# A change to a kernel

A Trainium2 kernel in raw Bass. Each change is traced through the code before it is run; then its result is given, and at the end why.

## The inputs

From the reference program:

~~~python
D_MODEL = 2048
BATCH = 1
SEQ = 512
DEPTH = 1
GRID_W = 64
CTX_LEN = 256
MLA_HEADS = 6
MLA_NOPE = 128
MLA_ROPE = 64
MLA_V = 128
MLA_Q_LORA = 512
MLA_KV_LORA = 256
ML_HEADS = 4
ML_DH = 192
ML_CHUNK = 64
ML_CONV = 3
NA_HEADS = 4
NA_DH = 128
NA_KR = 8
NA_KC = 16
D_FF = 256 * ((8 * D_MODEL // 3 + 255) // 256)
FFN_CONV = 3
ROPE_BASE = 10000.0
EPS = 1e-6
Q_BLOCK = 128
N_MOD = 6
MLA_W = MLA_HEADS * MLA_V
ML_W = ML_HEADS * ML_DH
NA_W = NA_HEADS * NA_DH
D_MIX = MLA_W + ML_W + NA_W
IN_SIZES = (MLA_Q_LORA, MLA_KV_LORA, MLA_ROPE, ML_W, ML_W, ML_W, ML_W, 2 * ML_HEADS, 2 * ML_HEADS, NA_W, NA_W, NA_W)
D_IN = sum(IN_SIZES)
IN_OFFSETS = tuple(sum(IN_SIZES[:i + 1]) for i in range(len(IN_SIZES) - 1))
kernel_name = 'hybrid_mla_mlstm_natten_convffn_dit'
_drawn_inputs = setup_inputs
def setup_inputs(seed: int = 0) -> dict:
    key = jax.random.key(seed)
    ks = jax.random.split(key, 25)
    f32 = jnp.float32
    L = DEPTH
    def nrm(i, shape, scale):
        return jax.random.normal(ks[i], shape, f32) * scale
    return {
        'x': nrm(0, (BATCH, SEQ, D_MODEL), 1.0),
        'c': nrm(1, (BATCH, D_MODEL), 1.0),
        'ctx': nrm(2, (BATCH, CTX_LEN, D_MODEL), 1.0),
        'c_ctx': nrm(3, (D_MODEL,), 1.0),
        'ada_w': nrm(4, (L, D_MODEL, N_MOD * D_MODEL), 0.5 * D_MODEL ** -0.5),
        'ada_b': nrm(5, (L, N_MOD * D_MODEL), 0.02),
        'norm1_g': 1.0 + nrm(6, (L, D_MODEL), 0.02),
        'norm2_g': 1.0 + nrm(7, (L, D_MODEL), 0.02),
        'w_in': nrm(8, (L, D_MODEL, D_IN), D_MODEL ** -0.5),
        'mla_q_norm': 1.0 + nrm(9, (L, MLA_Q_LORA), 0.02),
        'mla_kv_norm': 1.0 + nrm(10, (L, MLA_KV_LORA), 0.02),
        'mla_w_uq': nrm(11, (L, MLA_Q_LORA, MLA_HEADS * (MLA_NOPE + MLA_ROPE)), MLA_Q_LORA ** -0.5),
        'mla_w_uk': nrm(12, (L, MLA_KV_LORA, MLA_HEADS * MLA_NOPE), MLA_KV_LORA ** -0.5),
        'mla_w_uv': nrm(13, (L, MLA_KV_LORA, MLA_HEADS * MLA_V), MLA_KV_LORA ** -0.5),
        'ml_conv_w': nrm(14, (L, ML_CONV, 2 * ML_W), ML_CONV ** -0.5),
        'ml_conv_b': nrm(15, (L, 2 * ML_W), 0.02),
        'ml_i_bias': nrm(16, (L, 2, ML_HEADS), 0.1),
        'ml_f_bias': jnp.linspace(3.0, 6.0, ML_HEADS, dtype=f32) + nrm(17, (L, 2, ML_HEADS), 0.1),
        'na_rpb': nrm(18, (L, NA_HEADS, 2 * NA_KR - 1, 2 * NA_KC - 1), 0.1),
        'w_out': nrm(19, (L, D_MIX, D_MODEL), D_MIX ** -0.5),
        'ffn_w_up': nrm(20, (L, D_MODEL, 2 * D_FF), D_MODEL ** -0.5),
        'ffn_conv_w': nrm(21, (L, FFN_CONV, 2 * D_FF), FFN_CONV ** -0.5),
        'ffn_conv_b': nrm(22, (L, 2 * D_FF), 0.02),
        'ffn_w_down': nrm(23, (L, D_FF, D_MODEL), D_FF ** -0.5),
        'final_norm_g': 1.0 + nrm(24, (D_MODEL,), 0.02),
    }
def setup_inputs(seed=0):
    import zlib
    import numpy as np
    out = dict(_drawn_inputs(seed))
    spreads = {}
    factors = {'ctx': 3.367,
     'ada_b': 2.983,
     'norm1_g': 8.0,
     'norm2_g': 8.0,
     'mla_q_norm': 8.0,
     'mla_kv_norm': 8.0,
     'mla_w_uq': 3.843,
     'mla_w_uk': 4.146,
     'ml_conv_w': 2.955,
     'ml_conv_b': 64.0,
     'ml_i_bias': 28.896,
     'na_rpb': 8.0,
     'ffn_conv_b': 8.0,
     'final_norm_g': 8.212}
    for name, (base, spread) in spreads.items():
        noise = np.random.default_rng([zlib.crc32(name.encode()), seed]).standard_normal(out[name].shape)
        drawn = base * np.exp(spread * noise) if base else spread * noise
        out[name] = __import__('jax').numpy.asarray(drawn.astype(out[name].dtype))
    for name, factor in factors.items():
        out[name] = (out[name] * factor).astype(out[name].dtype)
    return out
~~~

## The kernel

This version passes the check below. Parts that the changes do not touch are left out, as marked.

~~~python
from contextlib import ExitStack
import concourse.bass as bass
from concourse import mybir
F32 = mybir.dt.float32
F32R = mybir.dt.float32r
ACT = mybir.ActivationFunctionType
ALU = mybir.AluOpType
AX_X = mybir.AxisListType.X
P = 128
DM, SEQ, CTX = 2048, 512, 256
TOK = SEQ + CTX
KT = DM // P
GRID_W = 64
ROWS = SEQ // GRID_W
MLA_H, NOPE, ROPE, MLA_V, Q_LORA, KV_LORA = 6, 128, 64, 128, 512, 256
# ... lines 16 to 57 left out
CONVS = [u for u, kind in enumerate(KINDS) if kind == "conv"]
VU = [u for u, kind in enumerate(KINDS) if kind == "value"]
# ... lines 60 to 68 left out
    def at(self, name, shape, offset, dt=F32):
# ... lines 70 to 80 left out
def build_program(nc, A, out):
    outer = ExitStack()
    with outer:
        def sb(name, shape, dt=F32, ctx=outer):
            return ctx.enter_context(nc.sbuf_tensor(name, shape, dt))
        def ps(name, shape, ctx):
            return ctx.enter_context(nc.psum_tensor(name, shape, F32))
        def sem(name):
            return outer.enter_context(nc.semaphore(name))
# ... lines 90 to 98 left out
        gfcol = sb("gfcol", [P, KT])
# ... lines 100 to 120 left out
        ends = stage_front(nc, A, sb, ps, front_sem, sem, proj, vtok, ones, eps, mod, bias_ada, g1col, g2col, gfcol, sc_ffn, lat)
        stage_mix(nc, A, sb, ps, sem, proj, vtok, mix, ones, eps, front, spent, ends, lat, early)
        stage_tail(nc, A, out, ground, ps, sem, ones, eps, mod, sc_ffn, gfcol, early)
def stage_front(nc, A, sb, ps, sem, pool_sem, proj, vtok, ones, eps, mod, bias_ada, g1col, g2col, gfcol, sc_ffn, lat):
# ... lines 125 to 129 left out
    with ExitStack() as ctx:
# ... lines 131 to 153 left out
        ssum, rstd = flat0[:, 0:TOK], flat0[:, TOK:2 * TOK]
# ... lines 155 to 170 left out
        rt = sem("n_root_done")
        rs = sem("n_rstd_done")
# ... lines 173 to 198 left out
        stored = [sem(f"i_stored{s}") for s in range(2)]
# ... lines 200 to 208 left out
        slot_free, done, last = [], [0, 0], [None, None]
        for e in range(NI):
# ... lines 211 to 213 left out
            else:
                done[e % 2] += 1
                last[e % 2] = (stored[e % 2], 16 * done[e % 2])
        ends += [(v_st, 16 * len(VU))] + [(stored[s], 16 * done[s]) for s in range(2)]
        with nc.Block() as block:
# ... lines 219 to 255 left out
            def _(pool):
# ... lines 257 to 261 left out
                pool.dma_start(gfcol[:, :], A["normf"]).then_inc(c_ld, 16)
# ... lines 263 to 283 left out
            def split_hi(act, u, s, i):
# ... lines 285 to 287 left out
                nc.scalar.activation(w_hi[s][:, :, :], raw[s][:, :, :], ACT.Copy).then_inc(hi_ok, 1)
            def store(act, e, slot, row, width):
                act.wait_ge(ev_ok, e + 1)
                act.dma_start(proj[bass.ds(row, P), 0:width], st[slot][:, 0:width]).then_inc(stored[slot], 16)
# ... lines 292 to 295 left out
            def take(act, u):
# ... lines 297 to 299 left out
                if KINDS[u] == "conv":
# ... lines 301 to 303 left out
                    nc.scalar.activation(st[slot][:, 0:w], pt[s][:, 0:w], ACT.Identity, bias=cw[:, c, 3:4],
                                         scale=cw[:, c, 1:2]).then_inc(mid_ok, 1)
                else:
                    nc.scalar.activation(st[slot][:, 0:w], pt[s][:, 0:w], ACT.Sigmoid if KINDS[u] == "gate" else ACT.Copy
                                         ).then_inc(ps_ok[s], 1)
            def give(act, u):
                s, slot, w = u % 2, (u + NF) % 2, width_of(u)
                if u - 1 in VU:
# ... lines 312 to 315 left out
                    nc.scalar.activation(vs[:, :, :].rearrange("p k c -> p (k c)"),
                                         px[:, 2 * (n % 2):2 * (n % 2) + 2, :].rearrange("p a c -> p (a c)")[:, 0:TOK],
                                         ACT.Copy).then_inc(vt_ok, 1)
# ... lines 319 to 327 left out
                act.dma_start(proj[row_at(u):row_at(u) + P, 0:w], st[slot][:, 0:w]).then_inc(stored[slot], 16)
            def first_out(act, e, n):
# ... lines 330 to 333 left out
                if e >= 2:
                    act.wait_ge(stored[e % 2], 16 * (e // 2))
                t = st[e % 2]
                if n < 2:
                    nc.scalar.activation(t[:, :], pt[n][:, 0:TOK], ACT.Copy).then_inc(ev_ok, 1)
                elif n < NFB:
                    nc.scalar.activation(t[:, 0:SEQ], px[:, n - 2, :], ACT.Copy).then_inc(half_ok, 1)
                    nc.scalar.activation(t[:, SEQ:TOK], pt[n - 2][:, TOK:1024], ACT.Copy).then_inc(ev_ok, 1)
                    act.wait_ge(half_ok, n - 1)
                else:
                    nc.scalar.activation(t[:, 0:SEQ], px[:, 2, :], ACT.Copy).then_inc(ev_ok, 1)
                store(act, e, e % 2, (n if n < NFB else NB) * P, TOK if n < NFB else SEQ)
            @block.scalar
            def _(act):
# ... lines 348 to 358 left out
                nc.scalar.activation(rstd[:, 0:SEQ], px[:, 0, :], ACT.Sqrt, bias=eps[:, 0:1],
                                     scale=1.0 / DM).then_inc(rt, 1)
                nc.scalar.activation(rstd[:, SEQ:TOK], px[:, 1, 0:CTX], ACT.Sqrt, bias=eps[:, 0:1],
                                     scale=1.0 / DM).then_inc(rt, 1)
                act.wait_ge(acc_ok, KT)
                for j in range(KT):
# ... lines 365 to 367 left out
                    nc.scalar.activation(st[j % 2][:, 0:2 * P], px[:, 3, 0:2 * P], ACT.Copy).then_inc(row_ok, 1)
# ... lines 369 to 371 left out
                    nc.scalar.activation(wf_hi[:, j % 3, :, :], wf[:, j % 3, :, :], ACT.Copy).then_inc(wfh, 1)
                    act.wait_ge(fl, 2 * (j + 1))
                    nc.scalar.activation(hn_hi[:, j, :], x32(j), ACT.Copy).then_inc(hh, 1)
                split_hi(act, 0, 0, 0)
                act.wait_ge(tr, KT)
                for e, n in enumerate(ORDER):
                    first_out(act, e, n)
                def ada_copy(r):
# ... lines 380 to 382 left out
                    nc.scalar.activation(rows_sb.rearrange("p (a c) -> p a c", a=2), px[:, 0:2, :],
                                         ACT.Copy).then_inc(rows_ok, 1)
                act.wait_ge(pro_mm, KT)
                split_hi(act, 1, 1, 0)
                for u in range(REST):
                    if u == REST - 1:
                        act.wait_ge(mod_ok, 2)
                        act.wait_ge(lat["q_ld"], 16)
                        for k in range(Q_LORA // P):
                            nc.scalar.activation(lat["qg"][:, k, :], lat["ql"][:, k, :], ACT.Copy, scale=lat["gq"][:, k:k + 1]
# ... lines 393 to 407 left out
            def ada_step(dve, k, g):
# ... lines 409 to 413 left out
                if isinstance(k, int) and k == 0:
                    nc.vector.tensor_scalar(acc[g], ada[g % 2], col, None, ALU.mult).then_inc(ada_ok, 1)
                else:
                    nc.vector.scalar_tensor_tensor(acc[g], ada[g % 2], col, acc[g], ALU.mult, ALU.add).then_inc(ada_ok, 1)
            @block.vector
            def _(dve):
# ... lines 420 to 426 left out
                dve.wait_ge(rt, 1)
                nc.vector.reciprocal(rstd[:, 0:SEQ], rstd[:, 0:SEQ]).then_inc(rs, 1)
                dve.wait_ge(rt, 2)
                nc.vector.reciprocal(rstd[:, SEQ:TOK], rstd[:, SEQ:TOK]).then_inc(rs, 1)
                dve.wait_ge(rs, 2)
                def normed(k):
                    nc.vector.tensor_tensor(x32(k), x32(k), rstd, ALU.mult).then_inc(xn, 1)
                normed(0)
                dve.wait_ge(c_ld, 128)
                for j in range(KT):
# ... lines 437 to 443 left out
                    nc.vector.tensor_scalar(scl[:, j, :], mod[:, KT + j, :], 1.0, g1col[:, j:j + 1], ALU.add,
                                            ALU.mult).then_inc(md, 1)
                    dve.wait_ge(md, 3 * j + 3)
                    dve.wait_ge(xn, j + 1)
                    for n, (a, b) in enumerate(((0, SEQ), (SEQ, TOK))):
                        nc.vector.tensor_scalar(x32(j, a, b), x32(j, a, b), scl[:, j, n:n + 1], mod[:, j, n:n + 1],
                                                ALU.mult, ALU.add).then_inc(fl, 1)
# ... lines 451 to 464 left out
                def outer_taps(u):
# ... lines 466 to 471 left out
                    for w in (0, 2):
                        for n, (a, b) in enumerate(spans):
                            to, frm = (slice(a + 1, b), slice(a, b - 1)) if w == 0 else (slice(a, b - 1), slice(a + 1, b))
                            y = st[slot][:, to]
                            ins = nc.vector.scalar_tensor_tensor(y, pt[s][:, frm], cw[:, c, w:w + 1], y, ALU.mult, ALU.add)
# ... lines 477 to 505 left out
                nc.vector.scalar_tensor_tensor(sc_ffn[:, :], mod[:, 4 * KT:5 * KT, 0], 1.0, g2col[:, :], ALU.add,
                                               ALU.mult).then_inc(mod_ok, 1)
# ... lines 508 to 513 left out
            def product(pe, i, s, both):
# ... lines 515 to 520 left out
                for k in range(KT):
                    for n, (w, x) in enumerate(((w_hi, hn_hi), (w_hi, hn_lo), (w_lo, hn_hi))):
# ... lines 523 to 527 left out
            def first_products(pe, k, part):
                pe.wait_ge(hl, k + 1)
                pe.wait_ge(wfl, k + 1)
                if k == 0:
                    pe.wait_ge(rt, 2)
                for e, t in tuple(enumerate(ORDER))[part]:
                    lat = pt[t][:, 0:SEQ] if t < 2 else px[:, t - 2, :]
                    for n, (w, x) in enumerate(((wf_hi, hn_hi), (wf_hi, hn_lo), (wf_lo, hn_hi))):
# ... lines 536 to 677 left out
def stage_mla(nc, A, arena, ps, sem, proj, ones, eps, ident, rqs, rows_st, front, spent, ends, ml, lat):
# ... lines 679 to 709 left out
    rt = sem("a_root_done")
    rs = sem("a_rstd_done")
# ... lines 712 to 733 left out
    with ExitStack() as c2:
# ... lines 735 to 737 left out
        with nc.Block() as block:
# ... lines 739 to 778 left out
            def _(act):
# ... lines 780 to 783 left out
                def read(j):
                    kind, n = JOBS[j]
                    act.wait_ge(up, j + 1)
                    if kind == "qn":
                        nc.scalar.activation(q_n[:, n, :], pj[j % 2][:, 0:SEQ], ACT.Copy).then_inc(ev[j % 2], 1)
                    elif kind == "kn":
                        nc.scalar.activation(k_n[:, n, :], pj[j % 2][:, 0:TOK], ACT.Copy).then_inc(ev[j % 2], 1)
                    else:
                        half = MLA_H * MLA_V // 2
                        nc.scalar.activation(v[:, n, :].rearrange("p (a c) -> p a c", a=2),
                                             pj[j % 2][:, :].rearrange("p (a c) -> p a c", a=2)[:, :, 0:half],
                                             ACT.Copy).then_inc(ev[j % 2], 1)
                for j, (kind, n) in enumerate(JOBS):
                    if j == 2:
                        act.wait_ge(ss_ok, 1)
                        nc.scalar.activation(rqs[:, :], sum_ps[0][:, 0:QT], ACT.Sqrt, bias=eps[:, 0:1],
                                             scale=1.0 / Q_LORA).then_inc(rt, 1)
                        act.wait_ge(ss_ok, 2)
                        nc.scalar.activation(rk[:, :], sum_ps[1][:, 0:TOK], ACT.Sqrt, bias=eps[:, 0:1],
                                             scale=1.0 / KV_LORA).then_inc(rt, 1)
                    if kind != "qr":
                        read(j)
                    if j == 2:
                        act.wait_ge(abs_ok, 1)
                        nc.scalar.activation(E, E, ACT.Exp, scale=-1.0).then_inc(exp_ok, 1)
# ... lines 809 to 811 left out
                    if (kind, n) == ("v", 0):
                        act.wait_ge(r_ld, 160)
                        act.wait_ge(m_ok, 1)
                        nc.scalar.activation(emr[0:4, :], M[0:4, CTX:TOK], ACT.Exp, scale=-1.0).then_inc(em_ok, 1)
                    if (kind, n) == ("v", 1):
                        nc.scalar.activation(emr[32:36, :], M[32:36, CTX:TOK][:, ::-1], ACT.Exp, scale=-1.0).then_inc(em_ok, 1)
            @block.vector
            def _(dve):
# ... lines 820 to 832 left out
                nc.vector.scalar_tensor_tensor(E, GF, -1.0, GF, ALU.mult, ALU.max).then_inc(abs_ok, 1)
                then(nc.vector.tensor_scalar(GI, GI, gb[:, 0:1], None, ALU.add))
                dve.wait_ge(rt, 1)
                nc.vector.reciprocal(rqs[:, :], rqs[:, :]).then_inc(rs, 1)
                dve.wait_ge(rs, 1)
                nc.vector.tensor_scalar(rqs[:, :], rqs[:, :], MLA_SCALE, None, ALU.mult).then_inc(rs, 1)
                dve.wait_ge(rt, 2)
                nc.vector.reciprocal(rk[:, :], rk[:, :]).then_inc(rs, 1)
                dve.wait_ge(rs, 3)
                dve.wait_ge(exp_ok, 1)
                nc.vector.tensor_scalar(U1, E, 1.0, None, ALU.add).then_inc(onep_ok, 1)
                for n in range(KK):
                    nc.vector.scalar_tensor_tensor(kl[:, n, :], kl[:, n, :], gk[:, n:n + 1], rk[:, :], ALU.mult,
                                                   ALU.mult).then_inc(nk_ok, 1)
# ... lines 847 to 849 left out
                then(nc.vector.reciprocal(M, M))
                then(nc.vector.tensor_tensor(L, L, E, ALU.mult))
                then(nc.vector.tensor_tensor(L, L, M, ALU.mult))
                then(nc.vector.scalar_tensor_tensor(E, U1, 0.0, E, ALU.is_equal, ALU.mult))
# ... lines 854 to 856 left out
                for i in range(PAIR):
                    j = MLA_H + i
                    dve.wait_ge(up, j + 1)
                    nc.vector.tensor_tensor(q_r[:, i, :], pj[j % 2][:, 0:SEQ], rope[:, 0, 0:SEQ], ALU.mult).then_inc(rp, 1)
                    nc.vector.tensor_tensor(t1[:, 0:SEQ], pj[j % 2][:, 512:512 + SEQ], rope[:, 1, 0:SEQ],
                                            ALU.mult).then_inc(ev[j % 2], 1)
# ... lines 863 to 866 left out
                nc.vector.tensor_tensor(k_r[:, :], kr[0][:, :], rope[:, 0, :], ALU.mult).then_inc(rp, 1)
                nc.vector.tensor_tensor(t1[:, :], kr[1][:, :], rope[:, 1, :], ALU.mult).then_inc(rp, 1)
# ... lines 869 to 879 left out
                then(nc.vector.tensor_tensor_scan(B, E, LS, 0.0, ALU.mult, ALU.add))
# ... lines 881 to 904 left out
            def _(pe):
                for j, (kind, n) in enumerate(JOBS):
# ... lines 907 to 955 left out
def stage_heads(nc, A, arena, ps, sem, proj, vtok, mix, ident, ones, rqs, rows_st, mla, ml, na, early):
    with ExitStack() as ctx:
        banks = ps("m_banks", [P, 8, SEQ], ctx)
        def bank(a, n=1):
# ... lines 960 to 985 left out
        with nc.Block() as block:
            @block.sync
            def _(sp):
# ... lines 989 to 1023 left out
                sp.wait_ge(one.stored[0], 16 * (MLA_H // 2))
                sp.wait_ge(one.stored[1], 16 * (MLA_H // 2))
# ... lines 1026 to 1028 left out
                sp.wait_ge(two.stored, 16 * ML_H)
# ... lines 1030 to 1089 left out
            def _(act):
                def head_out(h):
                    if h >= 2:
                        act.wait_ge(one.stored[h % 2], 16 * (h // 2))
                    nc.scalar.activation(one.o[h % 2][:, :], bank(6), ACT.Copy).then_inc(one.oe_ok, 1)
                    act.wait_ge(one.oe_ok, h + 1)
                    act.dma_start(mix[h * P:(h + 1) * P, :], one.o[h % 2][:, :]).then_inc(one.stored[h % 2], 16)
# ... lines 1097 to 1100 left out
                for n in range(2):
                    act.wait_ge(one.stored[n], 16 * (MLA_H // 2))
                def head_high(h):
                    if h == 0:
                        act.wait_ge(two.hg_ok, 2 * ML_H)
                    nc.scalar.activation(x_hi[:, LOADED + h, :], bank(2), ACT.Copy).then_inc(three.oe_ok, 1)
                def after(u):
                    if u == 10:
                        act.wait_ge(early["w_ld"], 16)
                        nc.scalar.activation(w_hi[:, :, :], w_raw[:, :, :], ACT.Copy).then_inc(early["hi_ok"], 1)
                    if u >= 11:
                        for k in range(3 * (u - 11), min(3 * (u - 11) + 3, LOADED)):
# ... lines 1113 to 1116 left out
                            nc.scalar.activation(x_hi[:, k, :], x_raw[:, k, :], ACT.Copy).then_inc(early["mh_ok"], 1)
# ... lines 1118 to 1120 left out
def softmax(nc, arena, at, sem, tag, heads, score, v, scale, bias, ident, lag, s_ps, t_ps, o_ps):
# ... lines 1122 to 1125 left out
    pn = [arena.at(f"{tag}_normed{n}", [P, TOK], at + 3072 * n) for n in range(lag)]
# ... lines 1127 to 1129 left out
    mx, nm, rsum, rinv = (arena.at(f"{tag}_{n}", [P, UNITS], at + 96 * i) for i, n in enumerate(("max", "negmax", "sum", "inv")))
# ... lines 1131 to 1148 left out
    f.stored = None if bias else [sem(f"{tag}_stored{n}") for n in range(2)]
    def tensor(pe, drain=None, after=None, ready=None):
# ... lines 1151 to 1159 left out
        for u in range(UNITS + lag):
# ... lines 1161 to 1170 left out
            if u >= lag:
# ... lines 1172 to 1176 left out
                for k in range(KEYT):
                    mm = nc.tensor.transpose(t_ps[:, k * P:(k + 1) * P], pn[w % lag][:, k * P:(k + 1) * P], ident[:, :])
# ... lines 1179 to 1182 left out
    def vector(dve, after=None, head_low=None):
# ... lines 1184 to 1190 left out
        def inverse(u):
            dve.wait_ge(e_ok, u + 1)
            nc.vector.reciprocal(rinv[:, u:u + 1], rsum[:, u:u + 1]).then_inc(r_ok, 1)
# ... lines 1194 to 1196 left out
        for u in range(UNITS + lag):
            if u < UNITS:
                dve.wait_ge(s_ok, u + 1)
                if bias:
                    if u >= 2:
                        dve.wait_ge(e_ok, u - 1)
                    nc.vector.scalar_tensor_tensor(sc[u % 2][:, 0:SEQ], s_ps[u % 2][:, 0:SEQ], scale,
                                                   bias(u // QT, u % QT), ALU.mult, ALU.add).then_inc(mx_ok, 1)
                    nc.vector.tensor_scalar(sc[u % 2][:, SEQ:TOK], s_ps[u % 2][:, SEQ:TOK], scale, None,
                                            ALU.mult).then_inc(b_ok, 1)
# ... lines 1207 to 1210 left out
                else:
                    nc.vector.tensor_reduce(mx[:, u:u + 1], s_ps[u % 2][:, 0:TOK], AX_X, ALU.max).then_inc(mx_ok, 1)
                    dve.wait_ge(mx_ok, u + 1)
                    nc.vector.tensor_scalar(nm[:, u:u + 1], mx[:, u:u + 1], scale(u % QT), -1.0, ALU.mult,
                                            ALU.mult).then_inc(nm_ok, 1)
# ... lines 1216 to 1228 left out
    def gpsimd(pool, after=None):
        for u in range(UNITS):
# ... lines 1231 to 1233 left out
            nc.gpsimd.tensor_scalar(pn[u % lag][:, :], pr[u % lag][:, :], rinv[:, u:u + 1], None, ALU.mult).then_inc(n_ok, 1)
            if after:
                after(u)
    def scalar(act, head_out, drain=None, after=None):
        def turned(w):
# ... lines 1239 to 1242 left out
            nc.scalar.activation(pT[h % 2][:, 0:4, t * P:(t + 1) * P],
                                 t_ps[:, 0:4 * P].rearrange("p (k q) -> p k q", q=P), ACT.Copy).then_inc(ta_ok, 1)
# ... lines 1245 to 1251 left out
        for u in range(UNITS + lag):
            if lag == 3 and u >= lag:
                turn_and_out(u)
            if u < UNITS:
# ... lines 1256 to 1258 left out
                src, k = (sc[u % 2][:, :], 1.0) if bias else (s_ps[u % 2][:, 0:TOK], scale(u % QT))
                nc.scalar.activation(pr[u % lag][:, :], src, ACT.Exp, bias=nm[:, u:u + 1], scale=k,
# ... lines 1261 to 1270 left out
def mlstm(nc, arena, sem, ml, bank, ident, ones):
# ... lines 1272 to 1308 left out
    stored = f.stored = sem("g_stored")
# ... lines 1310 to 1313 left out
        at = 0
# ... lines 1315 to 1322 left out
    def put(sp, h, mix):
        sp.wait_ge(hg_ok, 2 * (h + 1))
        r = MLA_H * MLA_V + h * ML_D
        sp.dma_start(mix[r:r + ML_D, :].rearrange("(a p) t -> p a t", p=HALF), ho[:, :, :]).then_inc(stored, 16)
    def added(pool, h):
        if h >= 1:
            pool.wait_ge(stored, 16 * h)
# ... lines 1330 to 1332 left out
    def gated(pool, h):
        for n in range(2):
            pool.wait_ge(ha_ok, 2 * h + n + 1)
            nc.gpsimd.tensor_tensor(ho[:, n, :], ho[:, n, :], og[:, 2 * h + n, :], ALU.mult).then_inc(hg_ok, 1)
# ... lines 1337 to 1366 left out
        at = 0
# ... lines 1368 to 1372 left out
    def scalar(act):
        def read_sums(h):
# ... lines 1375 to 1377 left out
            for d in range(2):
                for n in range(2):
                    nc.scalar.activation(num[:, 2 * d + n, :], o_ps[d][n], ACT.Copy).then_inc(oe_ok, 1)
# ... lines 1381 to 1386 left out
    def floors(dve, h):
# ... lines 1388 to 1390 left out
        for d in range(2):
# ... lines 1392 to 1394 left out
            nc.vector.scalar_tensor_tensor(dinv[DEN, d, :], num[DEN, 2 * d, :], -1.0, emb[DEN, ML_H * d + h, :],
                                           ALU.mult, ALU.max).then_inc(d_ok, 1)
# ... lines 1397 to 1399 left out
    def invert(dve, h, d):
        dve.wait_ge(d_ok, 4 * h + 3 + d)
        nc.vector.reciprocal(dinv[DEN, d, :], dinv[DEN, d, :]).then_inc(i_ok, 1)
    def invert_columns(dve):
        dve.wait_ge(cd_ok, 1)
        nc.vector.reciprocal(rcol[:, :], b_ps[:, 0:2 * QT]).then_inc(ci_ok, 1)
        dve.wait_ge(ci_ok, 1)
        for d in range(2):
            for t in range(QT):
                n = QT * d + t
                ins = nc.vector.tensor_scalar(dinv[:, d, t * P:(t + 1) * P], ident[:, :], rcol[:, n:n + 1], None, ALU.mult)
            ins.then_inc(i_ok, 1)
    def scaled(dve, h, d):
        dve.wait_ge(bc_ok, 2 * h + d + 1)
        dve.wait_ge(oe_ok, 4 * (h + 1))
        for n in range(2):
            a = num[0:HALF, 2 * d + n, :]
            nc.vector.tensor_tensor(a, a, b_ps[0:HALF, :], ALU.mult).then_inc(h_ok, 1)
    def vector(dve):
        def products(n):
# ... lines 1420 to 1422 left out
            if st >= QT:
                both = ring[s][:, :].rearrange("p (d t) -> p d t", d=2)
                nc.vector.scalar_tensor_tensor(both, s_ps[n % 3].unsqueeze(1).to_broadcast([P, 2, SEQ]), ML_SCALE,
                                               both, ALU.mult, ALU.mult).then_inc(a_ok, 1)
                return
            w1, w0 = lat_widths(st)
            for dst, frm in ((slice(0, w1), slice(0, w1)), (slice(w1, w1 + w0), slice(st * P, SEQ))):
                nc.vector.scalar_tensor_tensor(ring[s][:, dst], s_ps[n % 3][:, frm], ML_SCALE, ring[s][:, dst], ALU.mult,
                                               ALU.mult).then_inc(a_ok, 1)
        for n in range(UNITS):
            products(n)
            h, i = n // KEYT - 1, n % KEYT
            if h >= 0:
                if i == 0:
                    floors(dve, h)
                elif i < 3:
                    invert(dve, h, i - 1)
                elif i < 5:
                    scaled(dve, h, i - 3)
    def finish(dve, u):
# ... lines 1443 to 1447 left out
        elif u < 4:
            scaled(dve, h, u - 2)
# ... lines 1450 to 1508 left out
def stage_tail(nc, A, out, ground, ps, sem, ones, eps, mod, sc_ffn, gfcol, early):
# ... lines 1510 to 1515 left out
    with ExitStack() as ctx:
# ... lines 1517 to 1531 left out
        t4 = [ground.at(f"f_t4_{n}", [P, w, SEQ // 2], at) for n, (w, at) in enumerate(((2, 11776), (2, 208512), (4, 138880)))]
# ... lines 1533 to 1538 left out
        u_hi, u_lo, u_raw = ([[ground.at(f"f_u_{n}{b}_{j}", [P, SEQ], at + skip, kind) for j, at in enumerate(u_at[b])] for b in range(2)]
# ... lines 1540 to 1542 left out
        rstd = ssum[:, :]
# ... lines 1544 to 1547 left out
        pn = [ps(f"f_pn{n}", [P, SEQ], ctx) for n in range(2)]
# ... lines 1549 to 1554 left out
        rt = sem("f_root_done")
        rs = sem("f_rstd_done")
# ... lines 1557 to 1559 left out
        w_ld = [early["w_ld"], sem("f_w_loaded1")]
        hi_ok, lo_ok = early["hi_ok"], early["lo_ok"]
        mm_ok = sem("f_mm_done")
        mid_ok = sem("f_conv_middle")
        left_ok = sem("f_conv_left")
        ev_ok = sem("f_psum_read")
        gate_ok = sem("f_gate_silu")
        u_ok = sem("f_u_full")
# ... lines 1568 to 1573 stand in the diff
        th_ok = sem("f_form_hi_done")
        tl_ok = sem("f_form_lo_done")
        sd_ok = sem("f_shift_step_done")
        sl = [sem(f"f_block_loaded{n}") for n in range(2)]
        bs_ok = sem("f_block_summed")
        bh_ok = sem("f_block_hi_done")
        bl_ok = sem("f_block_lo_done")
        pq_ok = sem("f_part_done")
# ... lines 1582 to 1590 left out
        stored = sem("f_stored")
        F0 = KT
        HALF_T = SEQ // 2
        EARLY, LATE = slice(0, HALF_T), slice(HALF_T, SEQ)
        SUM_AT = 4
        def item(n):
            k, at = n % KT, EARLY if n < KT else LATE
            return k, at, h[:, k, at]
        bank = [[pt[0], pt[1], pb[0]], [pb[1], pf[0], pf[1]]]
# ... lines 1600 to 1620 left out
        def form(q, k):
            if q == 0:
                return x_hi[:, k, EARLY], x_lo[:, k, EARLY]
            if q in (1, 2):
                return t_hi[q - 1][:, k, :], t_lo[q - 1][:, k, :]
            if q == 3:
                return x_hi[:, HK + k, EARLY], x_lo[:, HK + k, EARLY]
            if q == 4:
                return t3[:, k, LATE], t3[:, k, EARLY]
            if q == 5:
                return x_hi[:, HK + k, LATE], x_lo[:, HK + k, LATE]
            return x_hi[:, k, LATE], x_lo[:, k, LATE]
# ... lines 1633 to 1640 left out
        with nc.Block() as block:
# ... lines 1642 to 1646 left out
            def _(sp):
# ... lines 1648 to 1701 left out
                sp.dma_start(h[:, 0:4, :], hd[:, 0:4, :]).then_inc(h_ld[0], 16)
                load_down(0, 2, 0)
                sp.wait_ge(u_first[2], 16 * (GT - 8))
                sp.dma_start(h[:, 4:KT, :], hd[:, 4:KT, :]).then_inc(h_ld[1], 16)
                put_u(last + PLAIN, 1)
                load_down(0, 3, 1)
                for g in range(GROUPS):
                    with sp.Fori(2 if g == 0 else 0, KT // 2) as m:
# ... lines 1710 to 1719 stand in the diff
                    pool.wait_ge(ev_ok, m + 1)
                    pool.dma_start(hd[:, m, :], h[:, m, :]).then_inc(h_st[max(0, m - KT + 3)], 16)
                def get_u(g, a, b, signal):
                    for j in range(a, b):
                        pool.dma_start(u_raw[g % 2][j][:, :], ud[GT * g + j, :, :]).then_inc(signal, 16)
                def kept(tiles):
                    for n in range(2):
                        pool.wait_ge(u_st[n], 16 * ((tiles + 1 - n) // 2))
# ... lines 1728 to 1732 left out
                get_u(0, 4, 8, u_first[1])
                pool.wait_ge(pq_ok, 7 * last + 6)
                get_u(0, 8, GT, u_first[2])
                kept(2 * GT)
                pool.wait_ge(pq_ok, 7 * PAIRS)
                get_u(1, 0, GT, u_ld[1])
                for g in range(2, GROUPS):
# ... lines 1740 to 1745 stand in the diff
                    act.wait_ge(mm_ok, t - 1)
                nc.scalar.activation(w_hi[s][:, 0:kt, :], raw[s][:, 0:kt, :], ACT.Copy).then_inc(hi_ok, 1)
            def square(act, t, n, m, s):
                act.wait_ge(ev_ok, t + 1)
                if positive(n - 1):
                    act.wait_ge(acc, n)
                nc.scalar.activation(sq[s], h[:, bass.ds(m, 1), :].rearrange("p a t -> p (a t)"),
# ... lines 1753 to 1757 left out
            def root(act, n, at):
                act.wait_ge(ss_ok, n)
                nc.scalar.activation(rstd[:, at], pn[(n - 1) % 2][:, 0:HALF_T], ACT.Sqrt, bias=eps[:, 0:1],
                                     scale=1.0 / DM).then_inc(rt, 1)
            def block_high(act, i, q, par, r):
# ... lines 1763 to 1772 left out
                nc.scalar.activation(slot_of(w_hi, q), source(par, q), ACT.Copy).then_inc(bh_ok, 1)
            def part_copy(act, i, q, par):
                act.wait_ge(pq_ok, 7 * i + q + 1)
                to, at, frm, turn = {0: (0, EARLY, 0, 1), 1: (1, LATE, 2, 2), 2: (0, LATE, 0, 1), 6: (1, EARLY, 0, 2)}[q]
                if positive(i) and q < 6:
                    act.wait_ge(cv_ok, 2 * (i - 1) + turn)
                nc.scalar.activation(c[to][:, at], bank[par][frm][:, 0:HALF_T], ACT.Copy).then_inc(ra_ok, 1)
            def block_middle(act, i, s):
# ... lines 1781 to 1788 left out
                nc.scalar.activation(y[s][:, :], c[s][:, :], ACT.Identity, bias=conv[:, col, 3:4].rearrange("p a b -> p (a b)"),
                                     scale=conv[:, col, 1:2].rearrange("p a b -> p (a b)")).then_inc(mid_ok, 1)
            def gate(act, done):
                act.wait_ge(*done)
                nc.scalar.activation(y[0][:, :], y[0][:, :], ACT.Silu).then_inc(gate_ok, 1)
            def u_high(act, g, j):
# ... lines 1795 to 1798 left out
                nc.scalar.activation(u_hi[g % 2][j][:, :], u_raw[g % 2][j][:, :], ACT.Copy).then_inc(uh_ok, 1)
            def form_high(act, q, k):
                if q == 1:
                    act.wait_ge(ts_ok, k + 1)
                    to, frm, shift = t_hi[0][:, k, :], h[:, k, LATE], None
                elif q == 2:
                    act.wait_ge(ts_ok, summed_by(2, k))
                    to, frm, shift = t_hi[1][:, k, :], h[:, HK + k, LATE], mod[:, 3 * KT + HK + k, 0:1]
                elif q == 4:
                    act.wait_ge(ts_ok, summed_by(4, k))
                    act.wait_ge(tl_ok, k + 1)
                    to, frm, shift = t3[:, k, LATE], h[:, k, EARLY], shd[:, k:k + 1]
                else:
                    act.wait_ge(ts_ok, summed_by(6, k))
                    to, frm, shift = x_hi[:, k, LATE], fourth(k), None
                if shift is None:
                    nc.scalar.activation(to, frm, ACT.Copy).then_inc(th_ok, 1)
# ... lines 1816 to 1821 left out
            def middle(act, n, s):
# ... lines 1823 to 1826 left out
                nc.scalar.activation(y[s][:, :], (pt if n else pf)[s][:, :], ACT.Identity, bias=conv[:, 2 * n + s, 3:4],
                                     scale=conv[:, 2 * n + s, 1:2]).then_inc(mid_ok, 1)
            @block.scalar
            def _(act):
                def out_pair(i):
                    split_hi(act, 2 * i + 1, 1, i, KT)
                    square(act, 2 * i, 2 * i, 2 * i, 0)
                    split_hi(act, 2 * i + 2, 0, i + 1, KT)
                    square(act, 2 * i + 1, 2 * i + 1, 2 * i + 1, 1)
                out_pair(0)
# ... lines 1837 to 1849 stand in the diff
                square_half(act, KT - 2, LATE, (ev_ok, KT - 1), KT - 2)
                for n in range(2, 8):
                    high(act, n)
                square_half(act, KT - 1, LATE, (ev_ok, KT), KT - 1)
                for n in range(8, 12):
                    high(act, n)
                root(act, 2, LATE)
                for n in range(12, KT):
# ... lines 1858 to 1860 left out
                nc.scalar.activation(w_hi[0][:, :, :], raw[0][:, :, :], ACT.Copy).then_inc(hi_ok, 1)
                act.wait_ge(mm_ok, F0)
                for n in range(KT, 2 * KT):
                    high(act, n)
                    if n == KT + HK:
                        act.wait_ge(w_ld[1], 16 * (KT // 2 + 2))
                        nc.scalar.activation(w_hi[1][:, :, :], raw[1][:, :, :], ACT.Copy).then_inc(hi_ok, 1)
# ... lines 1868 to 1913 left out
                def closing(i, par, r):
# ... lines 1915 to 1918 left out
                    else:
                        act.wait_ge(w_ld[0], 16 * (D0 // 2 + 1))
                        act.wait_ge(bl_ok, 7 * PAIRS)
                        nc.scalar.activation(down_hi[:, :, :], raw[0][:, 0:GT, :], ACT.Copy).then_inc(hi_ok, 1)
# ... lines 1923 to 1956 left out
                    else:
                        for m in range(KT // 2):
                            down_pair(m)
                            if m >= 1:
                                for j in range(2 * m - 2, min(2 * m, GT)):
                                    u_high(act, g + 1, j)
                split_hi(act, t + KT - 1, 1, i + KT // 2 - 1, GT)
                nc.scalar.activation(warm[:, :], eps[:, :], ACT.Sqrt)
# ... lines 1965 to 1973 stand in the diff
                    dve.wait_ge(mm_ok, t - 1)
                nc.vector.tensor_tensor(w_lo[s][:, 0:kt, :], raw[s][:, 0:kt, :], w_hi[s][:, 0:kt, :].bitcast(F32),
                                        ALU.subtract).then_inc(lo_ok, 1)
            def split_lo_into(dve, t, to, frm, high):
                dve.wait_ge(hi_ok, t)
                nc.vector.tensor_tensor(to[:, :, :], frm[:, :, :], high[:, :, :].bitcast(F32), ALU.subtract).then_inc(lo_ok, 1)
            def outer(dve, n, s):
# ... lines 1981 to 1983 left out
                nc.vector.scalar_tensor_tensor(y[s][:, 1:SEQ], src[:, 0:SEQ - 1], conv[:, 2 * n + s, 0:1], y[s][:, 1:SEQ],
                                               ALU.mult, ALU.add).then_inc(left_ok, 1)
                dve.wait_ge(left_ok, 2 * n + s + 1)
                nc.vector.scalar_tensor_tensor(y[s][:, 0:SEQ - 1], src[:, 1:SEQ], conv[:, 2 * n + s, 2:3], y[s][:, 0:SEQ - 1],
                                               ALU.mult, ALU.add).then_inc(ev_ok, 1)
            def block_outer(dve, i, s):
# ... lines 1990 to 1992 left out
                nc.vector.scalar_tensor_tensor(y[s][:, 1:SEQ], c[s][:, 0:SEQ - 1], conv[:, col, 0:1].rearrange(
                    "p a b -> p (a b)"), y[s][:, 1:SEQ], ALU.mult, ALU.add).then_inc(cl_ok, 1)
                dve.wait_ge(cl_ok, 2 * i + s + 1)
                nc.vector.scalar_tensor_tensor(y[s][:, 0:SEQ - 1], c[s][:, 1:SEQ], conv[:, col, 2:3].rearrange(
                    "p a b -> p (a b)"), y[s][:, 0:SEQ - 1], ALU.mult, ALU.add).then_inc(cv_ok, 1)
            def times(dve, n, par, stores, done):
                dve.wait_ge(gate_ok, n + 1)
                dve.wait_ge(*done)
                if positive(stores):
                    dve.wait_ge(u_st[par], 16 * stores)
                nc.vector.tensor_tensor(u_full[par][:, :], y[0][:, :], y[1][:, :], ALU.mult).then_inc(u_ok, 1)
# ... lines 2004 to 2007 left out
            def form_sum(dve, q, k):
                base, late, early, upper = h[:, k, LATE], h[:, HK + k, LATE], h[:, k, EARLY], h[:, HK + k, EARLY]
# ... lines 2010 to 2043 left out
            def part_add(dve, i, q, par):
                to, at, frm, copied = {3: (0, EARLY, 1, 1), 4: (1, LATE, 0, 2), 5: (0, LATE, 2, 3)}[q]
                dve.wait_ge(pq_ok, 7 * i + q + 1)
                dve.wait_ge(ra_ok, 4 * i + copied)
                nc.vector.tensor_tensor(c[to][:, at], bank[par][frm][:, 0:HALF_T], c[to][:, at], ALU.add).then_inc(rd_ok, 1)
            def form_low(dve, q, k):
                dve.wait_ge(th_ok, HK * {1: 0, 2: 1, 4: 2, 6: 3}[q] + k + 1)
                to, frm, high, shift = {
                    1: (t_lo[0][:, k, :], h[:, k, LATE], t_hi[0][:, k, :], None),
                    2: (t_lo[1][:, k, :], h[:, HK + k, LATE], t_hi[1][:, k, :], mod[:, 3 * KT + HK + k, 0:1]),
                    4: (t3[:, k, EARLY], h[:, k, EARLY], t3[:, k, LATE], shd[:, k:k + 1]),
                    6: (x_lo[:, k, LATE], fourth(k), x_hi[:, k, LATE], None)}[q]
                if shift is None:
# ... lines 2057 to 2059 left out
            def add(dve, t, m, s, group):
                dve.wait_ge(mm_ok, t + 1)
                ht = h[:, bass.ds(m, 1), :].rearrange("p a t -> p (a t)")
                nc.vector.scalar_tensor_tensor(ht, pt[s][:, :], mod[:, bass.ds(group * KT + m, 1), 0:1].rearrange(
                    "p a b -> p (a b)"), ht, ALU.mult, ALU.add).then_inc(ev_ok, 1)
# ... lines 2065 to 2068 left out
            def add_half(dve, m, at, done, group, read):
                dve.wait_ge(*done)
                src = (pt if at is EARLY else pb)[m % 2]
                nc.vector.scalar_tensor_tensor(h[:, m, at], src[:, 0:HALF_T], mod[:, group * KT + m, 0:1], h[:, m, at],
                                               ALU.mult, ALU.add).then_inc(read, 1)
# ... lines 2074 to 2077 left out
            def invert(dve, n, at):
                dve.wait_ge(rt, n)
                nc.vector.reciprocal(rstd[:, at], rstd[:, at]).then_inc(rs, 1)
                dve.wait_ge(rs, n)
            @block.vector
            def _(dve):
# ... lines 2084 to 2100 left out
                out_pair(1)
                dve.wait_ge(x_ld[1], 16)
                with dve.Fori(2, KT // 2 - 1) as i:
                    out_pair(i)
                def first_low(s):
                    dve.wait_ge(hi_ok, F0 + 1 + s)
                    nc.vector.tensor_tensor(first_lo[s][:, :, :], raw[s][:, :, :], first_hi[s][:, :, :].bitcast(F32),
                                            ALU.subtract).then_inc(lo_ok, 1)
# ... lines 2109 to 2119 stand in the diff
                        dve.wait_ge(h_st[max(0, n - KT + 3)], 16 if n else 16 * (KT - 2))
                    nc.vector.scalar_tensor_tensor(f, h[:, k, at], sc_ffn[:, k:k + 1], rstd[:, at],
                                                   ALU.mult, ALU.mult).then_inc(xn, 1)
                def low(n):
                    k, at, f = item(n)
                    dve.wait_ge(hh, n + 1)
                    nc.vector.scalar_tensor_tensor(x_lo[:, k, at], f, mod[:, 3 * KT + k, 0:1],
                                                   x_hi[:, k, at].bitcast(F32), ALU.add, ALU.subtract).then_inc(hl, 1)
                for n in range(2 * KT):
                    if n == 2:
                        add_half(dve, KT - 2, LATE, (mm_ok, KT - 1), 2, ev_ok)
                    if n == 4:
                        add_square_half(dve, KT - 2, LATE, KT + 1, KT + 1)
                    if n == 8:
                        add_half(dve, KT - 1, LATE, (mm_ok, KT), 2, ev_ok)
                    if n == 10:
                        add_square_half(dve, KT - 1, LATE, KT + 2, KT + 2)
                    if n == 14:
                        invert(dve, 2, LATE)
# ... lines 2139 to 2235 left out
                for g in range(GROUPS):
# ... lines 2237 to 2257 left out
                    else:
                        for m in range(KT // 2):
                            if g == 0 and m == 2:
                                dve.wait_ge(h_ld[1], 16)
                            down(m)
                            if m >= 1:
                                for j in range(2 * m - 2, min(2 * m, GT)):
# ... lines 2265 to 2271 stand in the diff
                add_square_half(dve, KT - 2, EARLY, 2 * KT + 1, 2 * KT + 2)
                add_half(dve, KT - 1, EARLY, (half_ok, 4), 5, read_ok)
                add_square_half(dve, KT - 1, EARLY, 2 * KT + 2, 2 * KT + 3)
                invert(dve, 3, EARLY)
                for n in range(2 * KT):
                    if n == 1:
                        add_half(dve, KT - 2, LATE, (mm_ok, t + KT - 1), 5, ev_ok)
                    if n == 3:
                        add_square_half(dve, KT - 2, LATE, 2 * KT + 3, 2 * KT + 4)
                    if n == 9:
                        add_half(dve, KT - 1, LATE, (mm_ok, t + KT), 5, ev_ok)
# ... lines 2283 to 2290 stand in the diff
                    pe.wait_ge(*free)
                elif positive(t - 1):
                    pe.wait_ge(ev_ok, t - 1)
                a, b = tiles or (w_hi[s], w_lo[s])
                for k in ks:
                    if first and k < LOADED:
                        pe.wait_ge(ml_ok, k + 1)
                    if loaded and k in loaded:
                        pe.wait_ge(*loaded[k])
                    for n, (m, v) in enumerate(((a, v_hi), (a, v_lo), (b, v_hi))):
# ... lines 2301 to 2303 left out
            def product_low_last(pe, t, ks, v_hi, v_lo, free):
# ... lines 2305 to 2307 left out
                for k in ks:
                    for n, v in enumerate((v_hi, v_lo)):
# ... lines 2310 to 2314 left out
            def half_products(pe, t, ks, v_hi, v_lo, sums):
                def one(s, at, to, done, mid=None):
                    for k in ks:
                        if mid and k == SUM_AT:
                            mid()
                        for n, (w, v) in enumerate(((w_hi, v_hi), (w_hi, v_lo), (w_lo, v_hi))):
                            mm = nc.tensor.matmul(to[s][:, 0:HALF_T], w[s][:, k, :], v(k, at), start=(k == 0 and n == 0),
                                                  stop=(k == len(ks) - 1 and n == 2))
                    mm.then_inc(done, 1)
                for s in range(2):
                    pe.wait_ge(lo_ok, t + s + 1)
                    pe.wait_ge(ev_ok, t + s - 1)
                    one(s, EARLY, pt, half_ok)
                one(0, LATE, pb, mm_ok, sums)
                one(1, LATE, pb, mm_ok)
            def part(pe, i, q, par):
# ... lines 2331 to 2348 left out
                for k in range(HK):
                    high, low = form(q, k)
                    for n, (w, v) in enumerate(((a, high), (a, low), (b, high))):
                        mm = nc.tensor.matmul(to[:, 0:HALF_T], w[:, k, :], v, start=(q in (0, 1, 3) and k == 0 and n == 0),
                                              stop=(k == HK - 1 and n == 2), skip_group_check=True)
                mm.then_inc(pq_ok, 1)
            def sum_half(pe, n, at, summed):
                pe.wait_ge(acc, summed)
                nc.tensor.matmul(pn[(n - 1) % 2][:, 0:HALF_T], ones[:, :], ssum[:, at], start=True, stop=True).then_inc(ss_ok, 1)
            def first_pair(pe):
                for n in range(2 * KT):
                    k, at, _ = item(n)
                    if n == SUM_AT:
                        sum_half(pe, 2, LATE, KT + 3)
                    pe.wait_ge(hl, n + 1)
                    for s in range(2):
                        if n == 0:
                            pe.wait_ge(lo_ok, F0 + 1 + s)
                        for m, (w, v) in enumerate(((first_hi, x_hi), (first_hi, x_lo), (first_lo, x_hi))):
# ... lines 2368 to 2372 left out
            def _(pe):
# ... lines 2374 to 2383 left out
                half_products(pe, KT - 2, every, in_hi, in_lo, lambda: sum_half(pe, 1, EARLY, KT + 1))
# ... lines 2385 to 2414 left out
                half_products(pe, t + KT - 2, ks, hidden_hi, hidden_lo, lambda: sum_half(pe, 3, EARLY, 2 * KT + 4))
                sum_half(pe, 4, LATE, 2 * KT + 6)
def layouts(x, c, ctx, c_ctx, ada_w, ada_b, norm1_g, norm2_g, w_in, mla_q_norm, mla_kv_norm,
# ... lines 2418 to 2424 left out
    def at(col):
        if col is None:
# ... lines 2427 to 2488 left out
~~~

## The check

Each version is built for the chip and then run in the instruction-level simulator with its race detector on. The run must end, and the outputs must be finite and agree with the reference within bounds. A version can fail by a data race, a semaphore race, a deadlock, NaN or inf, wrong values, a read of memory that it has not written, or a refusal by the build. The simulator fills memory that was never written with NaN and refuses most reads of bytes that still belong to an earlier tile.

## Change 1, to the kernel above

~~~diff
--- before.py
+++ after.py
@@ -1568,6 +1568,10 @@
         uh_ok = sem("f_u_hi_done")
         ul_ok = sem("f_u_lo_done")
         fin = sem("f_final")
+        fp_ok = sem("f_final_gpsimd")
+        gs_ok = sem("f_gain_taken")
+        rc_ok = sem("f_rstd_copied")
+        BY_POOL = range(9, 14)
         h_st = [sem(f"f_h_stored{n}") for n in range(3)]
         u_first = [sem(f"f_u_first_loaded{n}") for n in range(3)]
         ts_ok = sem("f_form_summed")
@@ -1710,10 +1714,12 @@
                         for s in range(2):
                             load_down(g, 2 * m + s, s)
                 rows = out.rearrange("(k p) t -> p k t", p=P)
-                for a, b, at in ((0, 8, EARLY), (8, 16, EARLY), (0, 4, LATE), (4, 8, LATE), (8, 12, LATE), (12, 16, LATE)):
-                    sp.wait_ge(fin, b if at is EARLY else KT + b)
+                for a, b, at, done, count in ((0, 8, EARLY, fin, 8), (8, 16, EARLY, fin, KT), (0, 5, LATE, fin, KT + 5),
+                                              (9, 12, LATE, fp_ok, 3), (5, 9, LATE, fin, KT + 9), (12, 14, LATE, fp_ok, 5),
+                                              (14, 16, LATE, fin, KT + 11)):
+                    sp.wait_ge(done, count)
                     sp.dma_start(rows[:, a:b, at], h[:, a:b, at]).then_inc(stored, 16)
-                sp.wait_ge(stored, 96)
+                sp.wait_ge(stored, 112)
             @block.gpsimd
             def _(pool):
                 for m in range(KT):
@@ -1740,6 +1746,10 @@
                     kept((g + 1) * GT)
                     pool.wait_ge(mm_ok, D0 + KT * (g - 1))
                     get_u(g, 0, GT, u_ld[g % 2])
+                pool.wait_ge(rc_ok, 1)
+                for n, k in enumerate(BY_POOL):
+                    pool.wait_ge(gs_ok, n + 1)
+                    nc.gpsimd.tensor_tensor(h[:, k, LATE], h[:, k, LATE], rstd[:, LATE], ALU.mult).then_inc(fp_ok, 1)
             def split_hi(act, t, s, i, kt):
                 act.wait_ge(w_ld[s], 16 * (i + 1))
                 if positive(t - 1):
@@ -1837,13 +1847,15 @@
                 with act.Fori(1, KT // 2 - 1) as i:
                     out_pair(i)
                 split_hi(act, KT - 1, 1, KT // 2 - 1, KT)
-                for s in range(2):
+                def first_high(s):
                     act.wait_ge(w_ld[s], 16 * (KT // 2 + 1))
                     nc.scalar.activation(first_hi[s][:, :, :], raw[s][:, :, :], ACT.Copy).then_inc(hi_ok, 1)
+                first_high(0)
                 nc.scalar.activation(warm[:, :], eps[:, :], ACT.Sqrt)
                 square_half(act, KT - 2, EARLY, (read_ok, 1), KT - 2)
                 square_half(act, KT - 1, EARLY, (read_ok, 2), KT - 1)
                 root(act, 1, EARLY)
+                first_high(1)
                 act.wait_ge(half_ok, 2)
                 high(act, 0)
                 high(act, 1)
@@ -1965,9 +1977,13 @@
                 square_half(act, KT - 2, EARLY, (read_ok, 3), 2 * KT + 1)
                 square_half(act, KT - 1, EARLY, (read_ok, 4), 2 * KT + 2)
                 root(act, 3, EARLY)
+                for k in BY_POOL:
+                    nc.scalar.activation(h[:, k, LATE], h[:, k, LATE], ACT.Copy, scale=gfcol[:, k:k + 1]).then_inc(gs_ok, 1)
                 square_half(act, KT - 2, LATE, (ev_ok, t + KT - 1), 2 * KT + 1)
                 square_half(act, KT - 1, LATE, (ev_ok, t + KT), 2 * KT + 2)
                 root(act, 4, LATE)
+                act.wait_ge(rs, 4)
+                nc.scalar.activation(rstd[:, LATE], pn[0][:, 0:HALF_T], ACT.Copy).then_inc(rc_ok, 1)
             def split_lo(dve, t, s, kt):
                 dve.wait_ge(hi_ok, t + 1)
                 if positive(t - 1):
@@ -2109,11 +2125,11 @@
                 split_lo(dve, KT - 1, 1, KT)
                 first_low(0)
                 add_half(dve, KT - 2, EARLY, (half_ok, 1), 2, read_ok)
-                first_low(1)
                 add_square_half(dve, KT - 2, EARLY, KT - 1, KT - 1)
                 add_half(dve, KT - 1, EARLY, (half_ok, 2), 2, read_ok)
                 add_square_half(dve, KT - 1, EARLY, KT, KT)
                 invert(dve, 1, EARLY)
+                first_low(1)
                 def normed(n):
                     k, at, f = item(n)
                     if n in (0, KT - 2, KT - 1):
@@ -2265,7 +2281,8 @@
                                     u_low(dve, g + 1, j)
                 def scaled(n):
                     k, at = item(n)[0:2]
-                    nc.vector.scalar_tensor_tensor(h[:, k, at], h[:, k, at], gfcol[:, k:k + 1], rstd[:, at],
+                    nc.vector.scalar_tensor_tensor(h[:, k, at], h[:, k, at], gfcol[:, k:k + 1],
+                                                   pn[0][:, 0:HALF_T] if at is LATE else rstd[:, at],
                                                    ALU.mult, ALU.mult).then_inc(fin, 1)
                 split_lo(dve, t + KT - 1, 1, GT)
                 add_half(dve, KT - 2, EARLY, (half_ok, 3), 5, read_ok)
@@ -2283,8 +2300,11 @@
                     if n == 11:
                         add_square_half(dve, KT - 1, LATE, 2 * KT + 4, 2 * KT + 5)
                     if n == KT:
-                        invert(dve, 4, LATE)
-                    scaled(n)
+                        dve.wait_ge(rt, 4)
+                        nc.vector.reciprocal(pn[0][:, 0:HALF_T], rstd[:, LATE]).then_inc(rs, 1)
+                        dve.wait_ge(rs, 4)
+                    if n - KT not in BY_POOL:
+                        scaled(n)
             def product(pe, t, s, ks, v_hi, v_lo, first=False, free=None, tiles=None, loaded=None):
                 pe.wait_ge(lo_ok, t + 1)
                 if free:
~~~

### Trace

1. The diff, hunk by hunk.
- H1: new semaphores `fp_ok`, `gs_ok`, `rc_ok`; `BY_POOL` = 9..13.
- H2: SP stores become seven, waiting on `fin` or `fp_ok`; the final wait is `stored` 112.
- H3: GpSimd multiplies `h[:, k, LATE]` by `rstd[:, LATE]` for k in 9..13.
- H4: `first_high(1)` moves after `root(act, 1, EARLY)` on ScalarE.
- H5: ScalarE scales `h[:, k, LATE]` by `gfcol` in place (`gs_ok`); at the end it copies `pn[0]` into `rstd[:, LATE]` (`rc_ok`).
- H6: `first_low(1)` moves after `invert(dve, 1, EARLY)`.
- H7: `scaled` reads `pn[0][:, 0:256]` for LATE items.
- H8: the fourth reciprocal writes into `pn[0]`; `scaled` skips n = 25..29.

2. Counts, with KT = 16. `fin` gets 16 from EARLY items, then one each for LATE k = 0..8 (17..25) and k = 14, 15 (26, 27).
- Store (0,5) needs 21, (5,9) needs 25, (14,16) needs 27 = KT + 11.
- `fp_ok` 3 covers k = 9..11, and 5 covers k = 12, 13.
- LATE ranges 0-5, 9-12, 5-9, 12-14, 14-16 cover all 16 columns. Seven DMAs × 16 = 112.
Each of `fin`, `fp_ok`, `gs_ok`, `rc_ok` has a single incrementing engine, so the counts agree.

3. H4 and H6, deadlock? ScalarE's `square_half(..., (read_ok, 1))` needs `add_half` EARLY on VectorE, which stands after `first_low(0)`; that waits `hi_ok` F0+1 = 17, given by `first_high(0)`, still first. `first_low(1)` waits `hi_ok` 18, given after `root(act, 1)`. That root needs `ss_ok` 1, from `sum_half(pe, 1, EARLY, 17)`, which needs `acc` from the `add_square_half` calls. These now precede `first_low(1)`, so no cycle forms. `lo_ok` 18 is awaited by `first_pair` at n = 0 and arrives before `normed(0)`. The increment order of `hi_ok` and `lo_ok` is unchanged, as nothing between the moved calls increments them.

4. Who reads `raw[1]` later, and who overwrites it? `w_ld[1]` reaches 16·(KT//2+2) by a later load into `raw[1]`. The SP lines that gate this load are left out, so that order cannot be traced.

5. H5, is `h[:, 9..13, LATE]` final when ScalarE scales it? The writers are `add(dve, t, m, s, 5)`, each with `.then_inc(ev_ok, 1)`. The scaling follows `root(act, 3, EARLY)`, which waits `ss_ok` 3. The chain runs: `sum_half(pe, 3, EARLY, 2*KT+4)` waits `acc` 36, which VectorE increments in `add_square_half(dve, KT-1, EARLY, ...)`, after all `add` calls for m ≤ 13. PE also waits `ev_ok` t+s−1 in `half_products`, which for s = 1 is t+14 and covers `add` for m = 13 directly. The VectorE writes are therefore ordered by semaphores.

6. Same engine: `square(act, ...)` reads `h[:, m, :]` earlier, and the new activation overwrites it. Is that read finished? Each square feeds a VectorE accumulate counted in `acc`. The `square_half(act, KT-2, EARLY, (read_ok, 3), 2*KT+1)` call carries a count of 33, and `ss_ok` 3 follows `acc` 36, which includes the accumulation of the squares of m ≤ 13. The sum of squares thus uses unscaled values, and the write is ordered after those reads by `act.wait_ge(ss_ok, n)`. VectorE's concurrent `scaled(0..15)` touches only EARLY bytes and the `add_half` LATE calls touch k = 14, 15, which are disjoint from these columns.

7. `gfcol` on ScalarE: it is loaded in `stage_front` under `c_ld`, in an earlier block, and VectorE waits `c_ld` 128 there. The chain of step 5 that ScalarE's scaling follows (`ss_ok` 3, from `acc` 36) passes through VectorE work after that wait. A `[P,1]` fp32 scale with `ACT.Copy` is an operand form that an ACTIVATE accepts; Copy is in every table set, so the later Sqrt needs no special care.

8. H8, write into PSUM `pn[0]`. `sum_half(pe, n)` uses `pn[(n-1) % 2]`: n = 3 gives `pn[0]`, n = 4 gives `pn[1]`. PE's last write to `pn[0]` is n = 3, and ScalarE reads it in `root(act, 3)` (`rt` 3). VectorE writes after `dve.wait_ge(rt, 4)`, which lies past `rt` 3. The output is fp32, a 4-byte write, which is legal for VectorE into PSUM. The input `rstd[:, LATE]` is written by `root(act, 4, LATE)` and covered by `rt` 4. `dve.wait_ge(rs, 4)` guards the same-engine read in `scaled(16)`. No later matmul accumulates onto it. In `scaled`, one tensor input is in PSUM, within the limit of one.

9. ScalarE's copy overwrites `rstd[:, LATE]`. The reciprocal read it, and `act.wait_ge(rs, 4)` fires on that instruction's completion. GpSimd reads it after `rc_ok` 1 and `gs_ok` n+1. Both GpSimd operands are SBUF, shape [128, 256]. The value is h·g·rstd, as before up to rounding order. VectorE no longer reads `rstd[:, LATE]` after the reciprocal, so the overwrite has no other reader.

10. Two readers of `pn[0]`. After `rs` reaches 4:
- VectorE: `dve.wait_ge(rs, 4)`, then `scaled(16)` .. `scaled(24)`, `scaled(30)`, `scaled(31)`, each reading `pn[0][:, 0:256]` on 128 partitions.
- ScalarE: `act.wait_ge(rs, 4)`, then the activation reading `pn[0][:, 0:256]`.
Does anything order the two? `rc_ok` is awaited only by `pool.wait_ge(rc_ok, 1)`. VectorE has no wait between `rs` 4 and `scaled(16)`, and ScalarE has no wait on `fin`. Both engines are released by the same increment and start on the same bank, `pn[0]` being [128, 512] fp32 = 2 KiB, in all four quadrants.
The Trainium skill, page "PSUM — Partial Sum Buffer", states that two different engines on one bank and quadrant at once raise a collision error, a ScalarE read against a VectorE read included, and that colliding readers mostly get wrong data. Being read against read does not close this. In the version before, `invert(dve, 4, LATE)` and `scaled` used SBUF only, so this pair is new. It is an unordered PSUM bank conflict, present on every schedule.

11. Other bank pairs. `root(act, 4)` reads `pn[1]` after `ss_ok` 4 and has finished before the reciprocal starts. `pn[0]` and `pn[1]` are separate 2 KiB tensors. GpSimd and VectorE contend for the shared SBUF port, which blocks without corrupting. No memory is added.

12. End-of-kernel waits. GpSimd's `rc_ok` wait comes after its last `get_u`, so no load is held back. SP's order 21, `fp_ok` 3, 25, `fp_ok` 5, 27 depends only on producers that never wait on SP's stores. Every wait is reachable.

13. Weighing. Counts, operand legality and values close in steps 2 to 9, 11 and 12; step 4 is untraceable. The single fault found is step 10: ScalarE's copy out of `pn[0]` and VectorE's `scaled(16)` onward read one PSUM bank with no semaphore between them. Whether the race detector counts a read-against-read bank conflict cannot be seen from the code, which leaves some room for a pass. The forecast is a data race of the PSUM bank-conflict kind, at the final LATE scaling.

Verdict before the run: it fails with a data race (chance of passing: 30 in 100).

### Result

The version failed with a data race.

~~~text
PsumBankConflict: PSUM bank conflict (core 0): Activation READ(f_pn0) and the earlier DVE READ(f_pn0) both use PSUM bank 6, partitions 0-31, and nothing orders them: the earlier instruction is DVE instruction #1830 and engine Activation is only synchronized with DVE instructions through #1819.
Prior Instruction I-9257 : DVE TensorScalarPtr out=[dt.float32@h_6427_set+7936:[[8192, 128], [1, 256]]] in=[dt.float32@h_6427_set+7936:[[8192, 128], [1, 256]], dt.float32@gfcol_set+15:[[16, 128], [1, 1]], dt.float32@f_pn0_set:[[512, 128], [1, 256]]] op0=AluOpType.mult reverse0=False op1=AluOpType.mult reverse1=False apply_transpose=False is_tensor_scalar_addr=False is_scalar_tensor_tensor=True is_tensor_tensor_scan=False negate_second_output=False  update:S[f_final]++1
Current Instruction I-7911 : ACT Activation wait:S[f_rstd_done]>=4 out=[dt.float32@f_c0_6410_set+256:[[512, 128], [1, 256]]] in=[dt.float32@f_pn0_set:[[512, 128], [1, 256]], 0, 1, 0] func=ActivationFunctionType.Copy  update:S[f_rstd_copied]++1
~~~

## Trying a fix

Step 10 found this: PSUM bank 6 is `f_pn0`. DVE #1830 writes `h` at +7936 = 15·512 + 256, so it is `scaled(31)`. Counting back eleven `scaled` calls puts the reciprocal at #1819, the last DVE instruction that the copy's `S[f_rstd_done]>=4` covers. VectorE must wait for `rc_ok` before `scaled(16)`.

~~~diff
--- before.py
+++ after.py
@@ -2304,4 +2304,5 @@
                         nc.vector.reciprocal(pn[0][:, 0:HALF_T], rstd[:, LATE]).then_inc(rs, 1)
                         dve.wait_ge(rs, 4)
+                        dve.wait_ge(rc_ok, 1)
                     if n - KT not in BY_POOL:
                         scaled(n)
~~~

`rc_ok` is raised when ScalarE's copy completes, so every later VectorE read of `pn[0]` follows it. The copy itself waits only for `rs` 4, which the reciprocal has already given, so no cycle arises. `rc_ok` keeps its single increment and gains a second waiter at the same count; no other count or address moves. What remains is a hidden fault in GpSimd's products or the last stores, whose orders close in steps 2, 9 and 12. Chance of passing: 90 in 100.

The patched version passed the check.

The run confirms the cause: with `dve.wait_ge(rc_ok, 1)` added, the conflict is gone and nothing further shows in the simulator (not run on a chip). The patch cures the fault. It gives up only the overlap of the copy with VectorE's LATE scaling, which two reads of one bank did not allow. The kept `dve.wait_ge(rs, 4)` is now redundant, as `rc_ok` is raised after `rs` 4.

## Why change 1 failed

The deciding rule is in the Trainium skill, page "PSUM — Partial Sum Buffer": two engines on one bank and quadrant at once collide, read against read included. Before the change no such pair existed here: `invert` and `scaled` worked on `rstd` in SBUF. On a chip, wherever the two reads overlap in time, the run would end with status 1004 and the colliding readers would mostly get wrong data (not run).

The trace in hindsight. Step 10 decided the verdict, and it holds. The result settles the doubt of step 13: the detector counts a read-against-read bank conflict.

Step 11's remark that GpSimd and VectorE contend for the shared SBUF port does not hold here. GpSimd's products start only after `rc_ok`, when VectorE has at most LATE `scaled` calls left. Each has one SBUF tensor input and one in PSUM, and by the Trainium skill's page "SBUF — State Buffer" an instruction with at most one SBUF input, outside the 2-port modes, does not contend. Nothing in the correctness argument depends on that remark.

Step 4 was left open on the left-out SP lines. Steps 3, 5 and 6 rested in part on left-out bodies such as `add_square_half` and the down loop, and step 7 on left-out `c_ld` loads. The patched version keeps those lines and passed, which settles them for the simulator only.

To carry over. When a change lets two of TensorE, ScalarE and VectorE access one PSUM bank in the same quadrant, check that semaphores order the two accesses, even if both only read or use different columns. One increment that releases both engines does not by itself order either against the other.
